# A change to a kernel

A Trainium2 kernel in raw Bass. Each change is traced through the code before it is run; then its result is given, and at the end why.

## The inputs

From the reference program:

~~~python
D_MODEL = 2048
BATCH = 1
SEQ = 256
DEPTH = 2
CHUNK = 64
N_MIXERS = 2
N_A = (DEPTH + N_MIXERS - 1) // N_MIXERS
N_B = DEPTH // N_MIXERS
NORM_EPS = 1e-6
SGU_BLOCK = 128
SGU_WIDTH = 2 * D_MODEL
SGU_GROUPS = 16
SGU_GROUP_DIM = SGU_WIDTH // SGU_GROUPS
MLA_HEADS = 16
Q_LORA_RANK = 448
KV_LORA_RANK = 512
QK_NOPE_DIM = 128
QK_ROPE_DIM = 64
V_HEAD_DIM = 128
MLA_WIDTH = MLA_HEADS * V_HEAD_DIM
ROPE_THETA = 10000.0
Q_BLOCK = 128
DEPTH_2 = 1
HG_HEADS = 8
HG_KDIM = 128
HG_VDIM = 128
HG_QF = HG_HEADS * HG_KDIM
HG_WIDTH = HG_HEADS * HG_VDIM
HG_CHUNK = 64
AT_HEADS = 16
AT_KV_HEADS = 2
AT_HEAD_DIM = 64
AT_GROUP = AT_HEADS // AT_KV_HEADS
AT_WIDTH = AT_HEADS * AT_HEAD_DIM
AT_KV_WIDTH = AT_KV_HEADS * AT_HEAD_DIM
WINDOW = 128
BLOCK = 128
D_FF = 4 * D_MODEL
EPS = 1e-6
SPLIT_SIZES = (HG_QF, HG_QF, HG_WIDTH, HG_WIDTH, AT_WIDTH, AT_KV_WIDTH, AT_KV_WIDTH, D_MODEL, D_MODEL)
D_IN = sum(SPLIT_SIZES)
_drawn_inputs = setup_inputs
def setup_inputs(seed=0):
    out = dict(first_inputs(seed))
    for name, value in second_inputs(seed + 1).items():
        if name != "x":
            out[name + "_2"] = value
    return out
def setup_inputs(seed=0):
    import zlib
    import numpy as np
    out = dict(_drawn_inputs(seed))
    spreads = {}
    factors = {'ada_b': 2.765,
     'sgu_norm_g': 5.411,
     'sgu_b_s': 4.506,
     'mla_q_norm_g': 7.779,
     'mla_kv_norm_g': 3.465,
     'q_norm_2': 3.831,
     'k_norm_2': 5.216,
     'sinks_2': 27.317}
    for name, (base, spread) in spreads.items():
        noise = np.random.default_rng([zlib.crc32(name.encode()), seed]).standard_normal(out[name].shape)
        drawn = base * np.exp(spread * noise) if base else spread * noise
        out[name] = __import__('jax').numpy.asarray(drawn.astype(out[name].dtype))
    for name, factor in factors.items():
        out[name] = (out[name] * factor).astype(out[name].dtype)
    return out
~~~

## The kernel

This version passes the check below. Parts that the changes do not touch are left out, as marked.

~~~python
from contextlib import ExitStack, contextmanager
import concourse.bass as bass
import numpy as np
from concourse import mybir
ALU = mybir.AluOpType
ACT = mybir.ActivationFunctionType
F32 = mybir.dt.float32
F32R = mybir.dt.float32r
BF16 = mybir.dt.bfloat16
U32 = mybir.dt.uint32
AX = mybir.AxisListType.X
P = 128
T = 2
S = 256
# ... lines 15 to 81 left out
HEADS_C = 2 * HEADS_W
def slot_chunks(h):
    group_ends = h % 4 == 3
    q = [("q", h + 1)]
    if h == HEADS - 1:
        return [("z", 2 * h + 1)]
    if group_ends:
        g = h // 4 + 1
        return [("k", 2 * g), ("k", 2 * g + 1)] + q + [("z", 2 * h + 1), ("v", 2 * g), ("v", 2 * g + 1), ("z", 2 * h + 2)]
    return q + [("z", 2 * h + 1), ("z", 2 * h + 2)]
def head_chunks():
    chunks = [("k", 0), ("k", 1), ("v", 0), ("v", 1), ("q", 0), ("z", 0)]
    for h in range(HEADS):
        chunks += slot_chunks(h)
    return chunks
PIECES = ((0, 0), (0, 1), (1, 0), (1, 1), (0, 2), (1, 2), (0, 3), (1, 3))
PAIRS = tuple((t, p) for t in range(2) for p in range(4)) + tuple((t, p) for p in range(4, 8) for t in range(2))
TILE_PAIRS = tuple((t, p) for t in range(2) for p in range(8))
def turned_place(k):
    return k + 8 if k < 8 else k - 4 if k < 12 else k - 12
def raw_of(chunk):
    g = chunk // 2
    if g < FIRST:
        j = g % PHASE_W
        return ADA_HEAD + g // PHASE_W * (PHASE_W + PHASE_A) + j + (min(j, PHASE_A) if g < FIRST - PHASE_W else (j + 1) // 3)
    if g < U_FIRST:
        return ADA_HEAD + PHASES * PHASE_A - 4 + g + (g - FIRST) // 2
    if g < U_LAST:
        return ADA_HEAD + PHASES * PHASE_A - 4 + g + (U_FIRST - FIRST) // 2 + (g - U_FIRST) // 4 * 3 + max(g % 4 - 1, 0)
    return ADA_HEAD + PHASES * PHASE_A + g + (min(g, MIXED) - FIRST) // 2 + min(max(g - HEADS_W, 0), 32) // 2 + (g == MIXED - 1)
def build(nc, d, out):
    ctx = ExitStack()
    with ctx:
        def sb(name, shape, dt=F32):
            return ctx.enter_context(nc.sbuf_tensor(name, shape, dt))
        def sem(name):
            return ctx.enter_context(nc.semaphore(name))
        cst = sb("cst", [P, C_END])
        va, vb = sb("va", [P, A_ROWS]), sb("vb", [P, B_ROWS])
        mod = sb("mod", [P, 2, 48])
        cond = sb("cond", [P, KT])
        hscale = sb("hscale", [P, KT])
        gpost = sb("gpost", [P, KT])
        ones = sb("ones", [P, 1])
        rows = sb("rows", [P, 272])
        ss, var, sd, rstd = (sb(k, [P, T]) for k in ("ss", "var", "sd", "rstd"))
        bss = sb("bss", [P, T, 4])
        xss = sb("xss", [P, T, 4])
        early = sb("early", [P, 1])
        cnt = sb("cnt", [P, T, 8, 6])
        agg, nmr = sb("agg", [P, 2 * T]), sb("nmr", [P, T])
        tick = sb("tick", [P, RAWS + 1])
        a_hi = ctx.enter_context(nc.sbuf_tensor("a_hi", [P, KT, S], F32R, align_bytes=2 * CW))
        a_lo = ctx.enter_context(nc.sbuf_tensor("a_lo", [P, KT, S], F32R, align_bytes=2 * CW))
        hi = ctx.enter_context(nc.sbuf_tensor("hi", [P, CHUNKS, CW], F32R, align_bytes=2 * CW))
        lo = ctx.enter_context(nc.sbuf_tensor("lo", [P, CHUNKS, CW], F32R, align_bytes=2 * CW))
        x = sb("x", [P, T, D])
        v = sb("v", [P, T, W2])
        y = sb("y", [P, T, D])
        raw = sb("raw", [P, RAWS, 2 * CW])
        stage = sb("stage", [P, T, NB])
        tf = sb("tf", [P, 2, NB])
        acc, acc_s, acc_b = sb("acc", [P, NB]), sb("acc_s", [P, NB]), sb("acc_b", [P, NB])
        with nc.sbuf_tensor("ws", [P, 16, P], F32) as ws, nc.sbuf_tensor("wt", [P, 16, P], F32) as wt, \
                nc.sbuf_tensor("gain", [P, W2], F32) as gain:
            xt = gain[:, :].rearrange("p (k s) -> p k s", k=KT)
        with ExitStack() as over:
            def ov(name, shape):
                return over.enter_context(nc.sbuf_tensor(name, shape, F32))
            qt_all = ov("qt_all", [P, 8, S])
            kt_all = ov("kt_all", [P, 2, S])
            v_at = ov("v_at", [P, T, P])
            qt_cur = ov("qt_cur", [P, S])
            swa_s = ov("swa_s", [P, 384])
            swa_pt = ov("swa_pt", [P, 384])
            h_qf = ov("h_qf", [P, 2, T, P])
            h_k, h_g, h_v, h_gate = (ov(k, [P, T, P]) for k in ("h_k", "h_g", "h_v", "h_gate"))
            h_junk = over.enter_context(nc.sbuf_tensor("h_junk", [P, T, P], BF16))
            h_cum = ov("h_cum", [P, S])
            h_e = ov("h_e", [P, 4, S])
            h_a, h_kt = ov("h_a", [P, T, P]), ov("h_kt", [P, T, P])
            h_s = ov("h_s", [P, 3, P])
            nrm = ov("nrm", [P, 3, T, 18])
            w_nm, w_sum, w_es, w_rec = (ov(k, [P, T]) for k in ("w_nm", "w_sum", "w_es", "w_rec"))
            h_n = ov("h_n", [P, 3, T])
        b_hi = ctx.enter_context(nc.sbuf_tensor("b_hi", [P, KT, S], F32R, align_bytes=2 * CW))
        b_lo = ctx.enter_context(nc.sbuf_tensor("b_lo", [P, KT, S], F32R, align_bytes=2 * CW))
        h_q, h_f, kdup = h_qf[:, 0, :, :], h_qf[:, 1, :, :], h_qf
        oml, lb = tf[:, :, :].rearrange("p a b -> p (a b)"), stage[:, :, :].rearrange("p a b -> p (a b)")
        h_d = acc[:, :].rearrange("p (a b) -> p a b", a=2)
        grow = v[:, 0, 0:D]
        block_junk = tf[:, :, :].rearrange("p a b -> p (a b)").bitcast(BF16)
        vflat = v[:, :, :].rearrange("p t n -> p (t n)")
        tile_junk = acc_b[:, :].bitcast(BF16)
        gated_junk = acc_s[:, :].bitcast(BF16)
        turned_x = tf[:, :, :].rearrange("p a (b e s) -> p (a b) e s", b=2, e=2)
        junk = stage[:, :, :].rearrange("p t n -> p (t n)").bitcast(BF16)
        m_qn, m_t, m_kr, m_qr = (y[:, 0, k * S:(k + 1) * S] for k in range(4))
        m_v = y[:, 0, 4 * S:8 * S].rearrange("p (t c) -> p t c", t=T)
        m_kn = y[:, 1, 4 * S:8 * S]
        m_s, m_pt = y[:, 1, 0:384], y[:, 1, 384:768]
        m_max, m_sum, m_rec = y[:, 1, 768:770], y[:, 1, 770:772], y[:, 1, 772:774]
        m_t2 = tf[:, 0, 0:S]
        ident = cst[:, C_ID:C_ID + P]
        tri = cst[:, C_TRI:C_TRI + P]
        ps = ctx.enter_context(nc.psum_tensor("ps", [P, 8, NB], F32))
        landed = [sem(f"raw_landed{k}") for k in range(RAWS)]
        raw_free, hi_ready, lo_ready, chunk_used = (sem(k) for k in ("raw_free", "hi_ready", "lo_ready", "chunk_used"))
        acc_free, stage_free = sem("acc_free"), sem("stage_free")
        small_landed, x_landed, gain_landed, rows_landed = (sem(k) for k in ("small_landed", "x_landed", "gain_landed", "rows_landed"))
        set_up = sem("set_up")
        vec_turned, vec_kept, cond_ready = sem("vec_turned"), sem("vec_kept"), sem("cond_ready")
        ada_acc, ada_summed, ada_kept = sem("ada_acc"), sem("ada_summed"), sem("ada_kept")
        t_turned, t_kept, t_hi, t_lo = (sem(k) for k in ("t_turned", "t_kept", "t_hi", "t_lo"))
        n_ss, n_var, n_sd, n_rstd, n_out = (sem(k) for k in ("n_ss", "n_var", "n_sd", "n_rstd", "n_out"))
        v_ready, ln_done, sp_turned, sp_kept, sp_mixed, vm_act, vm_vec = (sem(k) for k in ("v_ready", "ln_done", "sp_turned", "sp_kept", "sp_mixed", "vm_act", "vm_vec"))
        gain_cols, gate_rows, x_updated = sem("gain_cols"), sem("gate_rows"), sem("x_updated")
        dv_step, po_step = sem("dv_step"), sem("po_step")
        c_ready, kr_kept = sem("c_ready"), sem("kr_kept")
        m_qn_kept, m_kn_kept, m_v_kept, m_roped, m_scored, m_maxed, m_exped, m_turned, m_ptk, m_pv, m_rcp, m_out = (
            sem(k) for k in ("m_qn_kept", "m_kn_kept", "m_v_kept", "m_roped", "m_scored", "m_maxed", "m_exped", "m_turned", "m_ptk", "m_pv", "m_rcp", "m_out"))
        y_ready = sem("y_ready")
        q_cur, w_scored, w_maxed, w_exped, w_turned, w_ptk, w_pv, w_rcp, w_out = (
            sem(k) for k in ("q_cur", "w_scored", "w_maxed", "w_exped", "w_turned", "w_ptk", "w_pv", "w_rcp", "w_out"))
        h_in, h_fg, h_log, h_turned, h_cumk, h_diff, h_exp, h_prod, h_amm, h_am, h_ktk, h_upd, h_st, h_om, h_sq, h_v1, h_sd1, h_done = (
            sem(f"h_{k}") for k in ("in", "fg", "log", "turned", "cumk", "diff", "exp", "prod", "amm", "am", "ktk", "upd", "st", "om", "sq", "v1", "sd1", "done"))
        q_ss, q_sd, q_normed, q_turned, q_kept = (sem(k) for k in ("q_ss", "q_sd", "q_normed", "q_turned", "q_kept"))
        stored, ws_landed, ln_scaled = sem("stored"), sem("ws_landed"), sem("ln_scaled")
        vu_done = sem("vu_done")
        block_sq, gate_kept, y_gated = sem("block_sq"), sem("gate_kept"), sem("y_gated")
        half_done, x_done = sem("half_done"), sem("x_done")
        xt_kept, rounded, scales, centred = sem("xt_kept"), sem("rounded"), sem("scales"), sem("centred")
        lb_diff, lb_exp, h_gn, h_kf = (sem(k) for k in ("lb_diff", "lb_exp", "h_gn", "h_kf"))
        wt_zero, h_a_zero = sem("wt_zero"), sem("h_a_zero")
        lb_ready = sem("lb_ready")
        block = ctx.enter_context(nc.Block())
        def kslab(w, r, col, width=NB, kts=4):
            return w.rearrange("(k p) n -> p k n", p=P)[:, kts * r:kts * (r + 1), bass.ds(col, width)]
        def load(sp, n, *parts):
            k = n.raw.base % RAWS
            sp.wait_ge(raw_free, n.raw.at(1))
            for place, source, adds in parts:
                sp.dma_start(place(raw[:, k, :]), source).then_inc(landed[k], adds)
            n.raw.base += 1
        def whole(kts=4, width=NB):
            return lambda s: s[:, 0:kts * width].rearrange("p (k n) -> p k n", k=kts)
        def sp_block(sp, n, w, col, k0=0, slabs=4, ada=None, half=0):
            for g in range(slabs):
                load(sp, n, (whole(), kslab(w, k0 + g, col), LAND))
                if ada is not None and g % 2:
                    load(sp, n, (whole(), kslab(ada[0], 2 * half + g // 2, ada[1]), LAND))
        def sp_pairs(sp, n, w, col, n_turns, k0=0, slabs=4, ada=None):
            per = 8 * slabs // 4 + (4 if ada is not None else 0)
            with turns(sp, n, n_turns, raw=per) as i:
                for b in range(2):
                    a = None if ada is None else (ada[0], i * NB + ada[1])
                    sp_block(sp, n, w, i * (2 * NB) + (col + b * NB), k0, slabs, a, b)
        @block.sync
        def _(sp):
            n = Counts()
            sp.wait_ge(set_up, 2)
            sp.dma_start(cst[:, :], d["constants"]).then_inc(small_landed, 16)
            ra, rb = tf[:, 0, 0:P], tf[:, 0, P:2 * P]
            small = [
                (ra[A_C:A_C + 16], d["c"].rearrange("a (r q) -> (a r) q", q=P)),
                (ra[A_PRE:A_PRE + 32], d["pre_g"].rearrange("a (r q) -> (a r) q", q=P)),
                (ra[A_POST:A_POST + 32], d["post_g"].rearrange("a (r q) -> (a r) q", q=P)),
# ... lines 249 to 499 left out
        def _(act):
# ... lines 501 to 766 left out
            def mixed_turn(half, i, first=False, last=False):
                for e in range(2):
                    act_steps(act, n, 2)
                    act.wait_ge(w_maxed, n.swa.at(1))
                    for t in range(T):
                        c0, c1 = (0, P) if t == 0 else (P, 3 * P)
                        nc.scalar.activation(swa_s[:, c0:c1], swa_s[:, c0:c1], ACT.Exp, bias=w_nm[:, t:t + 1],
                                             accum_out=w_sum[:, t:t + 1]).then_inc(w_exped, 1)
                    nc.scalar.activation(w_es[:, :], w_nm[:, :], ACT.Exp,
# ... lines 776 to 779 left out
                    for t in range(T):
                        nc.scalar.activation(y[:, t, bass.ds(i * P + (1024 + half * 512 + e * 64), 64)],
                                             ps[:, 6, t * 64:(t + 1) * 64], ACT.Copy, scale=w_rec[:, t:t + 1]).then_inc(w_out, 1)
# ... lines 783 to 896 left out
        def then(dve, n, ins):
            ins.then_inc(dv_step, 1)
            n.dv.base += 1
            dve.wait_ge(dv_step, n.dv.at())
# ... lines 901 to 927 left out
        def dve_steps(dve, n, k, last=False, ada=False):
            for s in range(k):
                if not last or s < k - AHEAD:
                    lo_next(dve, n)
                if ada and n.chunk.base % 4 == 0:
                    ada_sum(dve, n, n.chunk.base // 4 % 4)
                n.chunk.base += 1
# ... lines 935 to 944 left out
        def blocks_norm(dve, n):
            n.bsq.base += 8
            dve.wait_ge(block_sq, 2 + n.bsq.base)
            then(dve, n, nc.vector.tensor_reduce(ss[:, :], bss[:, :, :], AX, ALU.add))
# ... lines 949 to 1008 left out
        def layer_in(dve, n, layer):
            then(dve, n, nc.vector.scalar_tensor_tensor(
# ... lines 1011 to 1019 left out
        def dve_tile_ss(dve, n, t, squares):
            then(dve, n, nc.vector.tensor_reduce(ss[:, t:t + 1], squares[:, t:t + 1, :], AX, ALU.add))
# ... lines 1022 to 1066 left out
        def _(dve):
# ... lines 1068 to 1087 left out
            def modulated(p):
# ... lines 1089 to 1091 left out
                then(dve, n, nc.vector.tensor_tensor(mod[:, 0, c4], mod[:, 0, c4], vb[:, B_ADA + 16 + 4 * p:B_ADA + 20 + 4 * p], ALU.add))
# ... lines 1093 to 1118 left out
            for p in range(PHASES):
                for j in range(PHASE_W):
# ... lines 1121 to 1134 left out
                    if p == 3 and j == 9:
# ... lines 1136 to 1138 left out
                        then(dve, n, ins)
# ... lines 1140 to 1181 left out
            then(dve, n, nc.vector.tensor_tensor(mod[:, 0, 32:48], mod[:, 0, 32:48], vb[:, B_ADA + 32:B_ADA + 48], ALU.add))
# ... lines 1183 to 1198 left out
            then(dve, n, nc.vector.tensor_tensor(mod[:, 1, 0:32], mod[:, 1, 0:32], vb[:, B_ADA + 48:B_ADA + 80], ALU.add))
# ... lines 1200 to 1267 left out
            def rotate(bank, c0, to, signal):
                nc.vector.tensor_tensor(m_t[0:64], ps[0:64, bank, c0:c0 + S], cst[0:64, C_ROPE:C_ROPE + S], ALU.mult)
                then(dve, n, nc.vector.tensor_tensor(m_t2[0:64], ps[64:128, bank, c0:c0 + S], cst[64:128, C_ROPE:C_ROPE + S], ALU.mult))
                nc.vector.tensor_tensor(to, m_t[0:64], m_t2[0:64], ALU.add).then_inc(signal, 1)
            def masked(h):
                dve.wait_ge(m_scored, h + 1)
                then(dve, n, nc.vector.scalar_tensor_tensor(out=m_s, in0=ps[:, 6, 0:384], scalar=MLA_SCALE,
                     in1=cst[:, C_MASK:C_MASK + 384], op0=ALU.mult, op1=ALU.add))
                nc.vector.tensor_reduce(m_t[:, 0:1], m_s[:, 0:P], AX, ALU.max)
                then(dve, n, nc.vector.tensor_reduce(m_t[:, 1:2], m_s[:, P:3 * P], AX, ALU.max))
# ... lines 1278 to 1342 left out
            then(dve, n, nc.vector.tensor_tensor(mod[:, 1, 32:48], mod[:, 1, 32:48], vb[:, B_ADA + 80:B_ADA + 96], ALU.add))
# ... lines 1344 to 1353 left out
            then(dve, n, nc.vector.tensor_scalar(rows[:, 128:192], rows[:, 128:192], 0.125, None, ALU.mult))
# ... lines 1355 to 1357 left out
            for k in range(4):
                piece = slice(k * S, (k + 1) * S)
                then(dve, n, nc.vector.reciprocal(lb[:, piece], oml[:, piece]))
                dve_steps(dve, n, 1)
            then(dve, n, nc.vector.tensor_tensor(oml, oml, lb, ALU.mult))
            dve_steps(dve, n, 1)
            then(dve, n, nc.vector.tensor_tensor(lb, oml, oml, ALU.subtract))
# ... lines 1365 to 1383 left out
            n.bsq.base += 1
            dve.wait_ge(block_sq, 2 + n.bsq.base)
            dve_tile_rstd(dve, n, 0)
            normal = lambda t, *blocks: [dve_x_normal(dve, t, b) for b in blocks]
            pairs = lambda *which: [dve_pair(dve, n, i, *TILE_PAIRS[i], None) for i in which]
            normal(0, 0, 1)
            dve_tile_ss(dve, n, 1, bss)
            normal(0, 2, 3)
            dve_tile_gated(dve, 1, banks, 1)
            dve_tile_rstd(dve, n, 1)
            dve_x_update(dve, 1, 0)
            dve_x_update(dve, 1, 1)
            pairs(0, 1)
            dve_x_update(dve, 1, 2)
            dve.wait_ge(acc_free, n.acc.base + 6)
            dve_x_update(dve, 1, 3)
            dve_steps(dve, n, 1)
            pairs(2, 3)
            n.acc.base += 2
            n.sq.base += 4
            dve.wait_ge(n_ss, n.sq.base)
            dve_tile_ss(dve, n, 1, xss)
            dve_tile_rstd(dve, n, 1)
            normal(1, 0, 1)
            dve_steps(dve, n, 1)
            pairs(4, 5)
            normal(1, 2, 3)
            dve_steps(dve, n, 1)
            pairs(6, 7, 8, 9, 10, 11, 12, 13)
            dve_steps(dve, n, 1)
            pairs(14, 15)
            dve_steps(dve, n, 2)
            def head_squares(k, evicted=None):
                h0, h1 = QK_HEADS[k]
                dve.wait_ge(acc_free, n.acc.base + 4 if evicted is None else evicted)
                sq = v[:, :, W2 - NB:W2 - NB + 64 * (h1 - h0)]
                then(dve, n, nc.vector.tensor_tensor(sq, y[:, :, 64 * h0:64 * h1], y[:, :, 64 * h0:64 * h1], ALU.mult))
                for t in range(T):
                    ins = nc.vector.tensor_reduce(nrm[:, 0, t, h0:h1], sq[:, t, :].rearrange("p (h c) -> p h c", c=64), AX, ALU.add)
                then(dve, n, ins)
                nc.vector.tensor_scalar(nrm[:, 0, :, h0:h1], nrm[:, 0, :, h0:h1], 1.0 / 64, EPS, ALU.mult, ALU.add).then_inc(q_ss, 1)
            def head_norms(k):
                h0, h1 = QK_HEADS[k]
                dve.wait_ge(q_sd, k + 1)
                then(dve, n, nc.vector.reciprocal(nrm[:, 2, :, h0:h1], nrm[:, 1, :, h0:h1]))
                for t in range(T):
                    yh = y[:, t, 64 * h0:64 * h1].rearrange("p (h c) -> p h c", c=64)
                    ins = nc.vector.tensor_tensor(yh, yh, nrm[:, 2, t, h0:h1].unsqueeze(2).broadcast_to([P, h1 - h0, 64]), ALU.mult)
                then(dve, n, ins)
                for t in range(T):
                    yh = y[:, t, 64 * h0:64 * h1].rearrange("p (h c) -> p h c", c=64)
                    if k:
                        ins = nc.vector.tensor_tensor(yh, yh, rows[:, 128:192].unsqueeze(1).broadcast_to([P, 8, 64]), ALU.mult)
                    else:
                        for e in range(2):
                            nc.vector.tensor_tensor(kdup[:, t, :, e * 64:(e + 1) * 64], yh,
                                                    rows[:, 192:256].unsqueeze(1).broadcast_to([P, 2, 64]), ALU.mult)
                        ins = nc.vector.tensor_copy(v_at[:, t, :], y[:, t, 1152:1280])
                ins.then_inc(q_normed, 1)
            def heads_kept(first, last):
                for g in range(first, last):
                    dve.wait_ge(q_turned, g + 1)
                    to = qt_all[:, 2 * g - 2:2 * g, :] if g else kt_all[:, :, :]
                    nc.vector.tensor_copy(to, ps[:, 4 + (g if g < 3 else 2 + g % 2), :].rearrange("p (k s) -> p k s", k=2)).then_inc(q_kept, 1)
            n.acc.base += 2
            dve_steps(dve, n, 2)
            head_squares(0)
            dve_steps(dve, n, 2)
            head_norms(0)
            dve_steps(dve, n, 2)
            dve_steps(dve, n, 2)
            n.acc.base += 2
            dve_steps(dve, n, 2)
            head_squares(1)
            dve_steps(dve, n, 2)
            head_norms(1)
            dve_steps(dve, n, 3)
            heads_kept(0, 3)
            dve_steps(dve, n, 1)
            n.acc.base += 2
# ... lines 1464 to 1470 stand in the diff
                    then(dve, n, nc.vector.scalar_tensor_tensor(out=swa_s[:, :], in0=cst[:, C_DIST:C_DIST + 384], scalar=slope,
                         in1=ps[:, 4, 0:384], op0=ALU.mult, op1=ALU.add))
# ... lines 1473 to 1479 stand in the diff
                    dve.wait_ge(w_turned, n.swa.at(1))
                    nc.vector.tensor_copy(swa_pt[:, :], ps[:, 5, 0:384]).then_inc(w_ptk, 1)
                    dve_steps(dve, n, 1)
                    n.swa.base += 1
                n.acc.base += 2
                if first:
                    head_squares(2, queries)
                dve_steps(dve, n, 2)
                dve.wait_ge(h_cumk, n.hg.at(1))
                cum = h_cum[:, :].rearrange("p (c s) -> p c s", s=64)
                for k, at in ((0, 31), (1, 63)):
                    ins = nc.vector.tensor_tensor(h_d[:, k, :].rearrange("p (c s) -> p c s", s=64), cum,
                                                  cum[:, :, at:at + 1].broadcast_to([P, 4, 64]), ALU.subtract)
                ins.then_inc(h_diff, 1)
                dve.wait_ge(h_exp, 4 * n.hg.at(1))
                qt, kt = ps[:, 4, 0:S], ps[:, 4, S:2 * S]
                nc.vector.tensor_tensor(h_e[:, 0, :], h_e[:, 0, :], qt, ALU.mult)
                nc.vector.tensor_tensor(h_e[:, 1, :], h_e[:, 1, :], kt, ALU.mult)
                nc.vector.tensor_tensor(h_cum[:, :], h_e[:, 2, :], qt, ALU.mult)
                nc.vector.tensor_tensor(h_e[:, 3, :], h_e[:, 3, :], kt, ALU.mult).then_inc(h_prod, 1)
                dve_steps(dve, n, 3)
                dve.wait_ge(h_amm, n.hg.at(1))
                nc.vector.memset(tick[:, RAWS:RAWS + 1], 0.0)
                for t in range(T):
                    ins = nc.vector.copy_predicated(h_a[:, t, :], tri.bitcast(U32), ps[:, 6, t * P:(t + 1) * P])
                ins.then_inc(h_am, 1)
                dve.wait_ge(h_upd, n.hg.at(1))
                then(dve, n, nc.vector.tensor_copy(h_s[:, 0, :], ps[:, 7, 256:384]))
                then(dve, n, nc.vector.scalar_tensor_tensor(out=h_s[:, 1, :], in0=h_s[:, 0, :], scalar=h_e[:, 2, 127:128],
                     in1=ps[:, 6, 256:384], op0=ALU.mult, op1=ALU.add))
                nc.vector.scalar_tensor_tensor(out=h_s[:, 2, :], in0=h_s[:, 1, :], scalar=h_e[:, 2, 191:192],
                                               in1=ps[:, 7, 384:512], op0=ALU.mult, op1=ALU.add).then_inc(h_st, 1)
                dve_steps(dve, n, 2)
                dve.wait_ge(h_sq, 2 * n.hg.at(1))
                nc.vector.tensor_scalar(h_n[:, 0, :], h_n[:, 0, :], 1.0 / P, EPS, ALU.mult, ALU.add).then_inc(h_v1, 1)
                dve.wait_ge(h_sd1, n.hg.at(1))
                then(dve, n, nc.vector.reciprocal(h_n[:, 2, :], h_n[:, 1, :]))
                dve.wait_ge(h_gn, n.hg.at(1))
                for t in range(T):
                    ins = nc.vector.scalar_tensor_tensor(out=y[:, t, bass.ds(i * P + half * 512, P)], in0=ps[:, 5, t * P:(t + 1) * P],
                                                         scalar=h_n[:, 2, t:t + 1], in1=h_gate[:, t, :], op0=ALU.mult, op1=ALU.mult)
                ins.then_inc(h_done, 1)
                n.hg.base += 1
                if first:
                    head_norms(2)
                if last:
                    for g in range(4):
                        dve_split(dve, n, 1, b_hi[:, 2 * g:2 * g + 2, :], b_lo[:, 2 * g:2 * g + 2, :], bank0=4 + g // 2 * 2)
                dve_steps(dve, n, 1)
                n.acc.base += 2
            mixed_turn(0, 0, first=True)
            with turns(dve, n, 3, raw=8, chunk=16, acc=4, swa=2, hg=1, dv=9) as i:
                mixed_turn(0, i + 1)
            heads_kept(3, 5)
            with turns(dve, n, 3, raw=8, chunk=16, acc=4, swa=2, hg=1, dv=9) as i:
                mixed_turn(1, i)
            mixed_turn(1, 3, last=True)
            attended = lambda g: dve_split(dve, n, 1, b_hi[:, 2 * g:2 * g + 2, :], b_lo[:, 2 * g:2 * g + 2, :], bank0=4 + (g - 4) // 2 * 2)
            mixed = lambda g: dve_split(dve, n, 1, a_hi[:, 2 * g:2 * g + 2, :], a_lo[:, 2 * g:2 * g + 2, :])
            gained = lambda g: dve_split(dve, n, 1, b_hi[:, 2 * g:2 * g + 2, :], b_lo[:, 2 * g:2 * g + 2, :],
                                         scale=lambda k: va[:, A_FFN + 2 * g + k:A_FFN + 2 * g + k + 1])
            for b in range(4):
                if b:
                    dve_steps(dve, n, 5)
                    mixed(2 * b - 2)
                    dve_steps(dve, n, 2)
                    mixed(2 * b - 1)
                    dve_steps(dve, n, 1)
                else:
                    for g in range(4):
                        attended(4 + g)
                        dve_steps(dve, n, 1)
                    dve_steps(dve, n, 4)
            for b in range(4):
                if b:
                    dve_steps(dve, n, 3)
                    gained(2 * b - 2)
                    dve_steps(dve, n, 3)
                    gained(2 * b - 1)
                    dve_steps(dve, n, 2)
# ... lines 1560 to 1840 left out
        def _(pe):
# ... lines 1842 to 2088 left out
            def mixed_turn(half, last=False):
# ... lines 2090 to 2095 left out
                def w_turn():
                    pe.wait_ge(w_exped, 3 * n.swa.at(1))
                    for k in range(3):
                        ins = nc.tensor.transpose(ps[:, 5, k * P:(k + 1) * P], swa_s[:, k * P:(k + 1) * P], ident)
# ... lines 2100 to 2217 left out
~~~

## The check

Each version is built for the chip and then run in the instruction-level simulator with its race detector on. The run must end, and the outputs must be finite and agree with the reference within bounds. A version can fail by a data race, a semaphore race, a deadlock, NaN or inf, wrong values, a read of memory that it has not written, or a refusal by the build. The simulator fills memory that was never written with NaN and refuses most reads of bytes that still belong to an earlier tile.

## Change 1, to the kernel above

~~~diff
--- before.py
+++ after.py
@@ -1464,7 +1464,8 @@
             queries = n.acc.base + 4
             def mixed_turn(half, i, first=False, last=False):
                 for e in range(2):
-                    dve_steps(dve, n, 1)
+                    if e == 0:
+                        dve_steps(dve, n, 1)
                     slope = cst[:, bass.ds(i * 2 + (C_SLOPE + 8 * half + e), 1)]
                     sink = rows[:, bass.ds(i * 2 + (256 + 8 * half + e), 1)]
                     dve.wait_ge(w_scored, n.swa.at(2))
@@ -1473,7 +1474,7 @@
                     nc.vector.tensor_reduce(w_rec[:, 0:1], swa_s[:, 0:P], AX, ALU.max)
                     then(dve, n, nc.vector.tensor_reduce(w_rec[:, 1:2], swa_s[:, P:3 * P], AX, ALU.max))
                     nc.vector.tensor_scalar(w_nm[:, :], w_rec[:, :], sink, -1.0, ALU.max, ALU.mult).then_inc(w_maxed, 1)
-                    dve_steps(dve, n, 2)
+                    dve_steps(dve, n, 2 + e)
                     dve.wait_ge(w_exped, 3 * n.swa.at(1))
                     then(dve, n, nc.vector.tensor_tensor(w_sum[:, :], w_sum[:, :], w_es[:, :], ALU.add))
                     nc.vector.reciprocal(w_rec[:, :], w_sum[:, :]).then_inc(w_rcp, 1)
~~~

### Trace

1. The hunks.
 - Hunk 1: the `dve_steps(dve, n, 1)` that opened each attention half now runs only for `e == 0`. For `e == 1`, one `lo_next` no longer precedes `dve.wait_ge(w_scored, n.swa.at(2))`. It touches the hi/lo chunk hand-off and `n.chunk.base`.
 - Hunk 2: the steps after `w_maxed` become `2 + e`, which is 2 for e=0 and 3 for e=1. No buffer, bank or shape changes.

2. Do the counts still balance? Before, one turn ran 1+2+1 for each e, so 8, then 2+3+2+1 = 8, total 16. Now e=0 runs 1+2+1 = 4, e=1 runs 0+3+1 = 4, and the tail runs 8, total 16. That matches `chunk=16` in `turns`. The number of `then` calls per turn is unchanged, so `dv=9` still holds. The first turn, a middle turn and the last turn all get the same sum. `n.acc.base` moves at the same places. The counts close.

3. Can the later lo step starve the tensor queue? Before the e=1 `w_scored` wait, DVE has now made 4 steps of the turn, formerly 5. `if not last or s < k - AHEAD` shows that the lo parts are made AHEAD chunks early. A deadlock needs the tensor engine to want the missing lo part before it scores e=1. The score and step order of PE (2090 to 2217) and the value of AHEAD are left out. The lead makes a cycle less likely, but no printed line proves it either way.

4. Can ACT starve? `act_steps(act, n, 2)` precedes `act.wait_ge(w_maxed, n.swa.at(1))`. A raw slot must be free for its chunks, and DVE frees one chunk later than before. The slot count RAWS is in omitted lines. One chunk is half of a raw slot (`raw=8, chunk=16`), so the delay is small. No cycle is visible.

5. Now the buffers across the e=0 to e=1 boundary, where DVE lost an instruction with waits.
 - `swa_s`: e=1 overwrites it. PE read it in `w_turn`, and DVE has passed `dve.wait_ge(w_turned, n.swa.at(1))` for e=0. Closed.
 - `w_nm`: ACT reads it in the three exponentials. DVE waited for `w_exped` at `3 * n.swa.at(1)`, which is 3 for the first head. Closed.
 - `w_sum` and `w_es`: DVE reads them before `w_rcp`, and ACT rewrites them only after the next `w_maxed`. Closed on DVE's side by its in-order queue and the `then` wait.
 - `swa_pt`: it is written only after the next `w_turned` wait, untouched by the move.

6. `w_rec` remains. For e=0 DVE writes `nc.vector.reciprocal(w_rec[:, :], w_sum[:, :]).then_inc(w_rcp, 1)`, and ACT reads it later: `ps[:, 6, t * 64:(t + 1) * 64], ACT.Copy, scale=w_rec[:, t:t + 1]).then_inc(w_out, 1)`. For e=1 DVE writes it again as a maximum: `nc.vector.tensor_reduce(w_rec[:, 0:1], swa_s[:, 0:P], AX, ALU.max)`. What orders ACT's read before that write? No printed DVE wait names `w_out`.

7. Trace e=0 of the first turn. DVE raises `w_ptk`, performs step 4, and moves to e=1. ACT still has to scale the PV result, which depends on `swa_pt`. Formerly DVE then ran step 5, whose lo part needs the matching hi part. ACT made 2 steps before `w_maxed`; if the omitted 776 to 779 hold two more, its fifth step follows both `w_out` copies. The hi-part wait in the removed step would then carry the order. The total of 4 steps per head on DVE fits this, but ACT's count is unseen.

8. Does `w_scored` carry the order instead? The score writes bank 4 and is raised by PE. PV uses bank 6, so the bank itself gives no reason to wait for `w_out` before scoring e=1. A PE chunk consumed there has a hi part made AHEAD chunks earlier, possibly before the copies. An unseen PE wait on `w_out` before the score would close this; none is printed.

9. At the turn boundary, the next e=0 keeps its step, and the `h_gn`, `h_exp` and `h_sq` waits also stand in between. Only the e=0 to e=1 boundary is exposed, in all eight turns.

10. Weighing: step totals are sound and a starvation cycle looks unlikely. The exposed access is the e=1 maximum into `w_rec` against ACT's scaled copies for e=0. The removed step is the only visible candidate for their order. The forecast is a data race on `w_rec`, with real doubt because PE's score waits are omitted.

Verdict before the run: it fails with a data race (chance of passing: 38 in 100).

### Result

The version failed with a data race.

~~~text
RaceCondition: Single-core race (core 0)
READ(w_rec) without proper synchronization with prior op WRITE(w_rec) which is DVE instruction #1534, but this READ is only synchronized with DVE instructions through #1531.
Prior Instruction I-8830 : DVE TensorReduce wait:S[dv_step]>=468 out=[dt.float32@w_rec_set:[[2, 128], [1, 1]]] in=[dt.float32@swa_s_set:[[384, 128], [1, 128]]] op=AluOpType.max axis=AxisListType.X 
Current Instruction I-4154 : ACT Activation wait:S[w_rcp]>=1 out=[dt.float32@y_set+1024:[[4096, 128], [1, 64]]] in=[dt.float32@ps_set+3072:[[4096, 128], [1, 64]], 0, dt.float32@w_rec_set:[[2, 128], [1, 1]], 0] func=ActivationFunctionType.Copy  update:S[w_out]++1
~~~

## Trying a fix

Step 6 found it and step 10 forecast it. I-8830 is the e=1 maximum into `w_rec`, DVE #1534. I-4154 is ACT's e=0 copy, waiting for `w_rcp` at 1, synchronized with DVE only through #1531. Nothing makes the maximum wait for `w_out`.

~~~diff
--- before.py
+++ after.py
@@ -1472,4 +1472,6 @@
                     then(dve, n, nc.vector.scalar_tensor_tensor(out=swa_s[:, :], in0=cst[:, C_DIST:C_DIST + 384], scalar=slope,
                          in1=ps[:, 4, 0:384], op0=ALU.mult, op1=ALU.add))
+                    if e:
+                        dve.wait_ge(w_out, 2 * n.swa.at())
                     nc.vector.tensor_reduce(w_rec[:, 0:1], swa_s[:, 0:P], AX, ALU.max)
                     then(dve, n, nc.vector.tensor_reduce(w_rec[:, 1:2], swa_s[:, P:3 * P], AX, ALU.max))
~~~

Each head raises `w_out` twice, and `n.swa.at()` counts the finished heads, so the e=1 wait starts at 2 and covers both copies. Later increments need the next `w_maxed`, hence follow the wait. The moved step stays moved. The new risk is a cycle if ACT or PE needs DVE's fifth step before those copies; likely the removed step already waited for a hi part made after them, so it is small. Chance of passing: 87 in 100.

The patched version failed with a data race.

~~~text
RaceCondition: Single-core race (core 0)
READ(w_rec) without proper synchronization with prior op WRITE(w_rec) which is DVE instruction #1534, but this READ is only synchronized with DVE instructions through #1531.
Prior Instruction I-8831 : DVE TensorReduce wait:S[w_out]>=2 out=[dt.float32@w_rec_set:[[2, 128], [1, 1]]] in=[dt.float32@swa_s_set:[[384, 128], [1, 128]]] op=AluOpType.max axis=AxisListType.X 
Current Instruction I-4154 : ACT Activation wait:S[w_rcp]>=1 out=[dt.float32@y_set+1024:[[4096, 128], [1, 64]]] in=[dt.float32@ps_set+3072:[[4096, 128], [1, 64]], 0, dt.float32@w_rec_set:[[2, 128], [1, 1]], 0] func=ActivationFunctionType.Copy  update:S[w_out]++1
~~~

### A second try, on top of the first

The first try named the right pair, but its patch fell short. Message: I-8831, the e=1 maximum and DVE #1534, passed `w_out` >= 2, yet I-4154, the e=0 copy, had not been ordered before it. Each head's copies add only two, so `w_out` likely had counts from left-out lines before the first head; the right target is then unprintable. #1531 fits the `swa_pt` copy behind `w_ptk`, which ACT reaches through PE; the lo step, `scalar_tensor_tensor` and this maximum follow. A repair should end the reuse of `w_rec` rather than guess a count. `w_es` is free here: DVE's sum has read it and passed its `then` wait, `w_exped` covers ACT's writes, and ACT rewrites it only after `w_maxed`. The reciprocal stays in `w_rec`, behind the next `w_exped`, which follows the old copies on ACT.

~~~diff
--- before.py
+++ after.py
@@ -1472,9 +1472,7 @@
                     then(dve, n, nc.vector.scalar_tensor_tensor(out=swa_s[:, :], in0=cst[:, C_DIST:C_DIST + 384], scalar=slope,
                          in1=ps[:, 4, 0:384], op0=ALU.mult, op1=ALU.add))
-                    if e:
-                        dve.wait_ge(w_out, 2 * n.swa.at())
-                    nc.vector.tensor_reduce(w_rec[:, 0:1], swa_s[:, 0:P], AX, ALU.max)
-                    then(dve, n, nc.vector.tensor_reduce(w_rec[:, 1:2], swa_s[:, P:3 * P], AX, ALU.max))
-                    nc.vector.tensor_scalar(w_nm[:, :], w_rec[:, :], sink, -1.0, ALU.max, ALU.mult).then_inc(w_maxed, 1)
+                    nc.vector.tensor_reduce(w_es[:, 0:1], swa_s[:, 0:P], AX, ALU.max)
+                    then(dve, n, nc.vector.tensor_reduce(w_es[:, 1:2], swa_s[:, P:3 * P], AX, ALU.max))
+                    nc.vector.tensor_scalar(w_nm[:, :], w_es[:, :], sink, -1.0, ALU.max, ALU.mult).then_inc(w_maxed, 1)
                     dve_steps(dve, n, 2 + e)
                     dve.wait_ge(w_exped, 3 * n.swa.at(1))
~~~

The maxima no longer touch the bytes that ACT's scaled copies read, and the existing `w_exped` and `w_maxed` waits guard `w_es` on both sides. No count, shape or allocation changes, and dropping the `w_out` wait removes its cycle risk. What remains is a left-out reader of `w_es`, or another order the removed lo step carried. The printed uses show neither, so a pass is likely. Chance of passing: 86 in 100.

The patched version passed the check.

The pass confirms that `w_es` can hold the maxima. The patch cures the fault on the printed lines, adds no wait, declares no tile and keeps both hunks; it was not run on a chip. The first forecast's "covers both copies" is false: the next message shows the wait for 2 passed with the copy not ordered before the write. Counts raised in left-out lines are a guess. That ACT's `w_es` write raises the third `w_exped` is an inference from `3 * n.swa.at(1)`.

## Why change 1 failed

The rule comes from the Trainium skill's architecture overview: engines run in parallel and are ordered only by semaphores. ACT's wait on `w_rcp` orders its read after the reciprocal, but orders nothing after the read. Before the change, `dve_steps(dve, n, 1)` stood between the two uses; likely a wait in `lo_next` on a later ACT hi part carried the order. On a chip a late ACT could scale by maxima (not run).

The trace in hindsight. Steps 6 and 7 decided it and hold: `w_rec` has two uses, no printed DVE wait names `w_out`, and the removed step was the visible candidate for the order. The recounts hold too: 4+4+8 = 16 steps per turn, 4 instead of 5 before the e=1 `w_scored` wait, and eight turns.

Steps 3, 4, 7 and 8 rested partly on left-out lines: AHEAD, the freeing of raw slots, ACT's step count and PE's waits. The result settles step 8's doubt, since `w_scored` did not carry the order. It is consistent with step 7's guess about the removed step but does not show its inner wait. The starvation doubts of steps 3 and 4 are settled for this check by the patched version, which keeps the same step placement.

The first try shows that a semaphore with a fitting name is not enough: the target also needs every place that raises it, and those lines were not all printed.

To carry over. When a chunk step is moved away from between two uses of a small scratch tile, check whether its hidden wait was the only order between another engine's last read and the next write. Check each reuse of the tile, including a temporary use under the same name. Before adding a wait for a count, find every place that raises the semaphore.
